# A change to a kernel

A Trainium2 kernel in raw Bass. Each change is traced through the code before it is run; then its result is given, and at the end why.

## The inputs

From the reference program:

~~~python
D_MODEL = 1024
BATCH = 1
SEQ = 256
DEPTH = 2
CHUNK = 64
MEM_LEN = 256
Q_BLOCK = 128
N_MIXERS = 2
DA_HEADS = 6
DA_HEAD_DIM = 64
DA_WIDTH = DA_HEADS * 2 * DA_HEAD_DIM
HG_HEADS = 6
HG_KEY_DIM = 128
HG_VAL_DIM = 128
HG_KEY_WIDTH = HG_HEADS * HG_KEY_DIM
HG_VAL_WIDTH = HG_HEADS * HG_VAL_DIM
MEM_HEADS = 4
MEM_HEAD_DIM = 64
MEM_WIDTH = MEM_HEADS * MEM_HEAD_DIM
MIX_WIDTH = DA_WIDTH + MEM_WIDTH
D_FF_DENSE = 2816
N_EXPERTS = 8
TOP_K = 2
D_FF_EXPERT = 3584
EPS = 1e-6
MASK_VALUE = -1e30
N_A = (DEPTH + 1) // 2
N_B = DEPTH // 2
F32 = jnp.float32
HEAD_DIM = 64
N_ATTN_HEADS = 8
N_KV_GROUPS = 2
GQA_RATIO = N_ATTN_HEADS // N_KV_GROUPS
ATTN_WIDTH = N_ATTN_HEADS * HEAD_DIM
N_MLP_GROUPS = 8
MLP_WIDTH = N_MLP_GROUPS * HEAD_DIM
MIX_WIDTH_2 = ATTN_WIDTH + MLP_WIDTH
KV_WIDTH = N_KV_GROUPS * HEAD_DIM
N_BRANCH = 3
GATE_WIDTH = N_ATTN_HEADS * N_BRANCH
IN_SIZES = [ATTN_WIDTH] + [KV_WIDTH] * 6 + [GATE_WIDTH, MLP_WIDTH, MLP_WIDTH]
ROT_DIM = HEAD_DIM // 4
def setup_inputs(seed=0):
    out = dict(first_inputs(seed))
    for name, value in second_inputs(seed + 1).items():
        if name != "x":
            out[name + "_2"] = value
    return out
def setup_inputs(seed=0):
    import zlib
    import numpy as np
    out = dict(_drawn_inputs(seed))
    spreads = {}
    factors = {'a_lam_q2': 2.778,
     'a_subln': 4.889,
     'a_mem_norm': 8.0,
     'b_norm_mix': 3.702,
     'b_out_norm': 7.601,
     'b_mem_norm': 8.0,
     'dense_norm': 3.977,
     'cmp_b1_2': 3.639,
     'gmlp_ln_g_2': 4.85,
     'gmlp_ln_b_2': 22.62,
     'ple_norm_g_2': 7.289,
     'moe_norm': 8.0}
    for name, (base, spread) in spreads.items():
        noise = np.random.default_rng([zlib.crc32(name.encode()), seed]).standard_normal(out[name].shape)
        drawn = base * np.exp(spread * noise) if base else spread * noise
        out[name] = __import__('jax').numpy.asarray(drawn.astype(out[name].dtype))
    for name, factor in factors.items():
        out[name] = (out[name] * factor).astype(out[name].dtype)
    return out
~~~

## The kernel

This version passes the check below. Parts that the changes do not touch are left out, as marked.

~~~python
import numpy as np
import concourse.bass as bass
from concourse import mybir
from concourse.alu_op_type import AluOpType as ALU
F32 = mybir.dt.float32
F32R = mybir.dt.float32r
I32 = mybir.dt.int32
U8 = mybir.dt.uint8
U32 = mybir.dt.uint32
ACT = mybir.ActivationFunctionType
AX_X = mybir.AxisListType.X
P = 128
S = 256
TT = S // P
D = 1024
KT = D // P
EPS = 1e-6
NEG = -1e30
FAR = 1e32
HEADS = 6
MEM_HEADS = 4
HD = 64
CH = 64
LAM_INIT = 0.8 - 0.6 * float(np.exp(-0.3 * 0))
SLOPES = [float(np.float32(2.0 ** (-8.0 * (h + 1) / HEADS))) for h in range(HEADS)]
FF = 2816
FE = 3584
NE = 8
TURN = 4
POOL_SHARE = 768
CAP = P
NH2 = 8
GROUPS = 2
NC = 15
CSTR = 16
PAIRS = 16
GW = 24
ETILES = FE // P
DENSE_AT = NE * ETILES
FFCOLS = 2 * D + D
SLOT = FFCOLS + 8
class Line:
    alone = None
    def __init__(self, nc, name, eng=None, step=1):
        self.nc, self.eng, self.step = nc, eng, step
        self.sem = nc.alloc_semaphore(name)
        self.reset()
    def reset(self):
        self.count, self.terms, self.seen = 0, (), {}
    def wait(self, *marks):
        for line, value, terms in marks:
            key = (line, terms)
            if self.seen.get(key, 0) >= value:
                continue
            self.seen[key] = value
            for loop, per_turn in terms:
                value = loop.index * per_turn + value
            self.eng.wait_ge(line.sem, value)
            if self.alone is not None and terms:
                self.eng.sem_inc(self.alone, 1)
    def mark(self, inst):
        inst.then_inc(self.sem, self.step)
        self.count += self.step
        return (self, self.count, self.terms)
    def __call__(self, marks, fn, *args, **kw):
        self.wait(*marks)
        return self.mark(fn(*args, **kw))
    def now(self):
        return (self, self.count, self.terms)
    def at(self, n):
        return (self, self.count + n * self.step, self.terms)
class Turns:
    met = None
    def __init__(self, nc, n, lines, per):
        self.nc, self.n, self.lines, self.per = nc, n, lines, per
        self.fori = nc.Fori(0, n)
    def __enter__(self):
        if any(q.terms for q in self.lines):
            for q in {q.eng: q for q in self.lines if q.eng is not None}.values():
                q.eng.sem_inc(self.met, 1)
        i = self.index = self.fori.__enter__()
        self.start = {q: q.count for q in self.lines}
        for q in self.lines:
            k = self.per.get(q, 0)
            q.terms += ((self, k),) if k else ()
            q.seen = {}
        return i
    def __exit__(self, *exc):
        for q in self.lines:
            k = self.per.get(q, 0)
            if exc[0] is None:
                assert q.count - self.start[q] == k, (q.sem.name, q.count - self.start[q], k)
            q.count = self.start[q] + self.n * k
            q.terms = q.terms[:-1] if k else q.terms
            q.seen = {}
        return self.fori.__exit__(*exc)
def before(mark):
    line, value, terms = mark
    assert value - terms[-1][1] > 0, (line.sem.name, value, terms)
    return (line, value - terms[-1][1], terms)
class Bank:
    def __init__(self, ap):
        self.ap, self.free = ap, ()
class Ring:
    def __init__(self, nc, sp, W, lines, split):
        self.nc, self.sp, self.W, self.lines, self.split = nc, sp, W, lines, split
        self.reset()
    def reset(self, slot_free=(), parts_free=()):
        self.free = [slot_free] * len(self.lines)
        self.parts_free = [parts_free] * 2
        self.sources, self.arrival, self.ready = [], {}, {}
        self.loaded = self.released = self.taken = 0
    def plan(self, sources, raw=False):
        self.sources += [(s, raw) for s in sources]
        self._fill()
    def _fill(self):
        n = len(self.lines)
        while self.loaded < len(self.sources) and self.loaded < self.released + n:
            k = self.loaded % n
            src = self.sources[self.loaded][0]
            self.sp.wait(*self.free[k])
            self.arrival[self.loaded] = self.lines[k].mark(
                self.nc.sync.dma_start(self.W[:, k, 0:src.shape[-1]], src))
            self.loaded += 1
    def _split(self, c):
        if c < len(self.sources) and not self.sources[c][1] and c not in self.ready:
            k = c % len(self.lines)
            width = self.sources[c][0].shape[-1]
            parity = c % 2
            made, read = self.split(self.W[:, k, :], width, parity, (self.arrival[c],), self.parts_free[parity])
            self.free[k] = read
            self.ready[c] = (parity, made)
            self.released = c + 1
            self._fill()
    def take(self):
        c = self.taken
        self._split(c)
        self.taken += 1
        return self.ready[c]
    def taken_by(self, mark):
        self.parts_free[(self.taken - 1) % 2] = (mark,)
        self._split(self.taken)
    def take_raw(self):
        c = self.taken
        self.taken += 1
        return self.W[:, c % len(self.lines), :], self.arrival[c]
    def taken_raw_by(self, mark):
        self.free[(self.taken - 1) % len(self.lines)] = (mark,)
        self.released = self.taken
        self._fill()
        self._split(self.taken)
def program(nc, dr, out):
    vec, act_e, pe_e, pool_e, sync = nc.vector, nc.scalar, nc.tensor, nc.gpsimd, nc.sync
    V = Line(nc, "vector_done", vec)
    A = Line(nc, "scalar_done", act_e)
    T = Line(nc, "tensor_done", pe_e)
    G = Line(nc, "gpsimd_done", pool_e)
    SP = Line(nc, "sync_done", sync)
    Turns.met = nc.alloc_semaphore("loop_entered")
    SP.alone = Turns.met
    AS = Line(nc, "high_part_split", act_e)
    VS = Line(nc, "low_part_split", vec)
    GS = Line(nc, "low_part_split_gpsimd", pool_e)
    TF = Line(nc, "ff_tensor_done", pe_e)
    VF = Line(nc, "ff_vector_done", vec)
    AF = Line(nc, "ff_scalar_done", act_e)
    VG = Line(nc, "gather_vector_done", vec)
    slots = [Line(nc, f"slot{k}_loaded", step=16) for k in range(TURN)]
    const_in = Line(nc, "constants_loaded", step=16)
    SEEDED = (TF, VF, AF, AS, VS, GS)
    mem_in = Line(nc, "memory_loaded", step=16)
    layer_in = Line(nc, "layer_loaded", step=16)
    stored = Line(nc, "result_stored", step=16)
    lines = [V, A, T, G, SP, AS, VS, GS, TF, VF, AF, VG, *slots, const_in, mem_in, layer_in]
    def seed():
        for q in SEEDED:
            q.eng.sem_inc(q.sem, 64)
            q.count += 64
    seed()
    def sb(name, shape, dt=F32):
        return nc.alloc_sbuf_tensor(name, shape, dt)
    X = sb("residual", [P, TT, D])
    HT = sb("hidden_columns", [P, KT, S])
    XN = sb("normalised_rows", [P, TT, D])
    HH = sb("hidden_columns_high", [P, KT, S], F32R)
    HL = sb("hidden_columns_low", [P, KT, S], F32R)
    KVB = sb("memory_keys_values_b", [P, 4, S])
    WH = sb("weights_high", [P, 2, 2 * D], F32R)
    WL = sb("weights_low", [P, 2, 2 * D], F32R)
    DH = sb("down_weights_high", [P, 2, D], F32R)
    DL = sb("down_weights_low", [P, 2, D], F32R)
    W = sb("weight_ring", [P, TURN, SLOT])
    AH = sb("gated_columns_high", [P, 2, S], F32R)
    AL = sb("gated_columns_low", [P, 2, S], F32R)
    GC = sb("gated_columns", [P, 2, S])
    SG = sb("silu_columns", [P, 2, S])
    IDENT = sb("identity", [P, P])
    DIST = sb("distance", [P, 384])
    CAUS = sb("causal", [P, 384])
    LEVEL = sb("level_masks", [P, 8, P], U8)
    RESET = sb("chunk_reset", [P, S])
    TRIL = sb("keep_lower", [P, P])
    ROPE = sb("rope", [P, TT, 16])
    CROPE = sb("rope_compressed", [NC, 16])
    CMPA = sb("compressed_mask_add", [P, TT, NC])
    CMPK = sb("compressed_mask_keep", [P, TT, NC])
    IOTA = sb("expert_numbers", [P, NE])
    PLACE = sb("place_numbers", [P, CAP])
    ONES = sb("ones", [P, P])
    GAINS = sb("gains", [P, 7, KT])
    SMALL = sb("small_parameters", [P, 10])
    LBL = sb("bound_logits", [P, HEADS])
    ROUT = sb("router", [P, KT, NE])
    FING = sb("row_gain", [P, D])
    ST = sb("statistics", [P, 160])
    STI = sb("indices", [P, 16], U32)
    ARENA = sb("arena", [P, 11264])
    PS = nc.alloc_psum_tensor("banks", [P, 8, 512], F32)
    banks = [Bank(PS[:, b, :]) for b in range(8)]
    def f32(ap):
        return ap.bitcast(F32)
    def split_part(raw, high, low, n, share, arrived, free):
        AS.wait(*arrived)
        VS.wait(*arrived)
        h = AS(free, act_e.copy, high[:, 0:n], raw[:, 0:n])
        v = VS((h, *free), vec.tensor_tensor, low[:, 0:n - share], raw[:, 0:n - share], f32(high[:, 0:n - share]),
               ALU.subtract)
        if not share:
            return (h, v)
        GS.wait(*arrived)
        g = GS((h, *free), pool_e.tensor_tensor, low[:, n - share:n], raw[:, n - share:n],
               f32(high[:, n - share:n]), ALU.subtract)
        return (h, v, g)
    def split_chunk(raw, width, parity, arrived, free):
        made = split_part(raw, WH[:, parity, :], WL[:, parity, :], width, 0, arrived, free)
        return made, made
    ring = Ring(nc, SP, W, slots, split_chunk)
    def product(to, lh, ll, rh, rl, first, last):
        pe_e.matmul(to, lh, rh, start=first, stop=False)
        pe_e.matmul(to, lh, rl, start=False, stop=False)
        return pe_e.matmul(to, ll, rh, start=False, stop=last)
    used = [0]
    def room(*shape):
        n = int(np.prod(shape))
        a, used[0] = used[0], used[0] + n
        assert used[0] <= 11264, used[0]
        ap = ARENA[:, a:a + n]
        if len(shape) == 2:
            ap = ap.rearrange("p (a b) -> p a b", a=shape[0])
        if len(shape) == 3:
            ap = ap.rearrange("p (a b c) -> p a b c", a=shape[0], b=shape[1])
        return ap
    stat_used = [0]
    def stat(n=1):
        if stat_used[0] + n > 160:
            stat_used[0] = 0
        a = stat_used[0]
        stat_used[0] += n
        return ST[:, a:a + n]
    def spread(ap, n):
        return ap.unsqueeze(2).broadcast_to([ap.shape[0], ap.shape[1], n])
    def root(ssq, n, width, ready):
        m = V(ready, vec.tensor_scalar, ssq, ssq, 1.0 / width, EPS, ALU.mult, ALU.add)
        m = A((m,), act_e.activation, ssq, ssq, ACT.Sqrt)
        return V((m,), vec.reciprocal, ssq, ssq)
    def turn(src, n, gain, dst, ready, free=()):
        marks, k = [], 0
# ... lines 268 to 289 left out
        return tuple(marks[-8:])
    def rms_scale(src, dst, width, ready, free=()):
        ssq = stat(TT)
        marks = []
        for t in range(TT):
            marks.append(A((*ready, *free), act_e.activation, dst[:, t, :], src[:, t, :], ACT.Square,
                           accum_out=ssq[:, t:t + 1]))
        r = root(ssq, TT, width, tuple(marks))
        return tuple(A((r,), act_e.activation, dst[:, t, :], src[:, t, :], ACT.Copy, scale=ssq[:, t:t + 1])
                     for t in range(TT))
    def norm_columns(src, gain, dst, ready, free=()):
        m = rms_scale(src, XN, D, ready, (T.now(), V.now()))
        return turn(lambda t, c: XN[:, t, c * P:(c + 1) * P], KT, gain, dst, m, free)
    bank_turn = [0]
    def next_bank():
        bank_turn[0] += 1
        return banks[4 + bank_turn[0] % 4]
# ... lines 307 to 326 left out
    def copy_to(dst, scale=1.0, func=ACT.Copy):
        def go(c, seen, m):
            return (A((m,), act_e.activation, dst[:, 2 * c:2 * c + 2, :], seen, func, scale=scale),)
        return go
    def copy_rows(dst, scale=1.0, func=ACT.Copy):
        def go(c, seen, m):
            return (A((m,), act_e.activation, dst[:, :, c * 256:(c + 1) * 256], seen, func, scale=scale),)
        return go
    def add_rows(dst):
        def go(c, seen, m):
            part = dst[:, :, c * 256:(c + 1) * 256]
            return (V((m,), vec.tensor_tensor, part, part, seen, ALU.add),)
        return go
    TRI = [(0, P, 0), (1, S, P)]
    FULL = [(0, S, 0), (1, S, S)]
    def attend(heads, segs, q_of, k_of, v_of, prepare, finish, ready, bufs, vw, keys=P, keep=None, maps=1):
        ncol = max(c + n for _, n, c in segs)
        P_, PT = bufs
        state = {}
        def scores(h):
            got = []
            for m in range(maps):
                bank = banks[(h * maps + m) % 4]
                T.wait(*ready, *bank.free)
                for q, n, c in segs:
                    last = pe_e.matmul(bank.ap[:, c:c + n], q_of(h, m, q), k_of(h, m, n), start=True, stop=True)
                got.append((bank, T.mark(last)))
            state[h] = got
# ... lines 355 to 443 left out
    KVA = room(4, S)
    MT = room(KT, S)
    LEVEL4 = room(8, P).bitcast(I32)
    for dst, name in ((X, "x"), (IDENT, "ident"), (DIST, "dist"), (CAUS, "causal"), (LEVEL4, "levels"),
                      (RESET, "reset"), (TRIL, "tri"), (ROPE, "rope"), (CROPE, "crope"), (CMPA, "cmp_add"),
                      (CMPK, "cmp_keep"), (IOTA, "iota"), (PLACE, "place"), (GAINS, "gains"), (SMALL, "small"), (LBL, "b_lb_logits"),
                      (ROUT, "moe_router")):
        const_in.mark(act_e.dma_start(dst if name == "levels" else dst[:], dr[name]))
    consts = const_in.now()
    mem_in.mark(act_e.dma_start(XN[:], dr["mem"]))
    ring.plan([dr[w][c] for w in ("a_w_mem_kv", "b_w_mem_kv") for c in range(2)]
              + [dr["a_w_in"][c] for c in range(10)] + [dr["a_w_out"][c] for c in range(4)])
    ones = V((), vec.memset, ONES[:, :], 1.0)
    for q in (V, A, T, G):
        q.wait(consts)
    V((), vec.tensor_copy, LEVEL[:, :, :], LEVEL4)
    g_amix, g_amem, g_bmix, g_bmem, g_dense, g_moe = (GAINS[:, i, :] for i in range(6))
    LAM = sb("lambda", [P, 1])[:, :]
    prod = stat(2)
# ... lines 463 to 471 left out
    GA = sb("gain_a", [P, KT])[:, :]
    GB = sb("gain_b", [P, KT])[:, :]
# ... lines 474 to 477 left out
    LB = sb("bound", [P, HEADS])[:, :]
    OMLB = sb("one_less_bound", [P, HEADS])[:, :]
# ... lines 480 to 484 left out
    lb_ready = V((m,), vec.tensor_scalar, OMLB, LB, -1.0, 1.0, ALU.mult, ALU.add)
    m = tuple(A((mem_in.now(),), act_e.activation, HT[:, 4 * t:4 * t + 4, :].rearrange("p a b -> p (a b)"),
                XN[:, t, :], ACT.Square, accum_out=ST[:, 150 + t:151 + t]) for t in range(TT))
    r = root(ST[:, 150:152], TT, D, m)
# ... lines 489 to 500 left out
    def mixer_memory(kv, qm, O, ready, bufs):
        kT, v = kv[:, 0:2, :], kv[:, 2:4, :]
        def rows_of(h):
            return slice(64 * (h % 2), 64 * (h % 2) + 64)
        def finish(h, seen, tot, m):
            return V((m,), vec.tensor_tensor, O[:, :, 768 + h * HD:768 + (h + 1) * HD], seen, spread(tot, HD),
                     ALU.mult)
        return attend(MEM_HEADS, FULL, lambda h, m, q: qm[rows_of(h), h // 2, q * P:(q + 1) * P],
                      lambda h, m, n: kT[rows_of(h), h // 2, 0:n], lambda h, i: v[:, i, h * HD:(h + 1) * HD],
                      None, finish, (*memory_kv, *ready), bufs, HD)
    def head_norm(O, ready):
        heads = O[:, :, 0:768]
        ssq = stat(TT * HEADS)
        for t in range(TT):
            sq = A(ready, act_e.activation, XN[:, t, 0:768], heads[:, t, :], ACT.Square)
        sq = V((sq,), vec.tensor_reduce, ssq.rearrange("p (t h) -> p t h", t=TT),
               XN[:, :, 0:768].rearrange("p t (h e) -> p t h e", h=HEADS), AX_X, ALU.add)
        r = root(ssq, 12, P, (sq,))
        for t in range(TT):
            part = heads[:, t, :].rearrange("p (h e) -> p h e", h=HEADS)
            r2 = V((r,), vec.tensor_tensor, part, part, spread(ssq[:, t * HEADS:(t + 1) * HEADS], P), ALU.mult)
        return r2
# ... lines 523 to 525 left out
    O = room(TT, D)
# ... lines 527 to 531 left out
    def half(m):
        return slice(64 * m, 64 * m + 64)
    def with_distance(h, mine, raw, ready):
        return V(ready, vec.scalar_tensor_tensor, mine, DIST[:, :], -SLOPES[h], raw, ALU.mult, ALU.add)
    def diff_out(h, seen, tot, m):
        return A((m,), act_e.copy, O[:, :, h * P:(h + 1) * P], seen)
# ... lines 538 to 545 left out
    def start_anew():
        nc.all_engine_barrier()
        for q in lines:
            pool_e.sem_clear(q.sem)
            q.reset()
        nc.all_engine_barrier()
        ring.reset()
        for b in banks:
            b.free = ()
        seed()
    class Swiglu:
        vector_ops, scalar_ops = 3, 1
        def __call__(self, ff, j, gate, up, made):
            w, b = ff.width, j % 2
            a = AF((made, ff.tile_done(j - 2)), act_e.activation, SG[:, b, 0:w], gate, ACT.Silu)
            return self.parts(ff, j, a, SG[:, b, 0:w], up, ())
        def parts(self, ff, j, a, one, other, ready):
            w, b = ff.width, j % 2
            v = VF((a, *ready, ff.tile_done(j - 2)), vec.tensor_tensor, GC[:, b, 0:w], one, other, ALU.mult)
            v = VF((v, ff.down_done(j - 2)), vec.tensor_copy, AH[:, b, 0:w], GC[:, b, 0:w])
            return VF((v,), vec.tensor_tensor, AL[:, b, 0:w], GC[:, b, 0:w], f32(AH[:, b, 0:w]), ALU.subtract)
    class Conv(Swiglu):
        vector_ops, scalar_ops = 9, 1
        def __call__(self, ff, j, gate, up, made):
            c = W[:, j % TURN, FFCOLS:FFCOLS + 8]
            VF.wait(made, ff.tile_done(j - 1))
            done = []
            for i, src in enumerate((gate, up)):
                k, buf = c[:, 4 * i:4 * i + 4], CV[:, i, :]
                v = VF((), vec.tensor_scalar, buf, src, k[:, 2:3], k[:, 3:4], ALU.mult, ALU.add)
                v = VF((v,), vec.scalar_tensor_tensor, buf[:, 1:S], src[:, 0:S - 1], k[:, 1:2], buf[:, 1:S],
                       ALU.mult, ALU.add)
                done.append(VF((v,), vec.scalar_tensor_tensor, buf[:, 2:S], src[:, 0:S - 2], k[:, 0:1],
                               buf[:, 2:S], ALU.mult, ALU.add))
            a = AF((done[0], ff.tile_done(j - 2)), act_e.activation, SG[:, j % 2, :], CV[:, 0, :], ACT.Silu)
            return self.parts(ff, j, a, SG[:, j % 2, :], CV[:, 1, :], (done[1],))
    class Chunks:
        def __init__(self, ap, first, width=FFCOLS):
            self.ap, self.first, self.width = ap, first, width
        def __call__(self, n):
            at = self.first + n
            if isinstance(at, int):
                return self.ap[at]
            return self.ap[bass.ds(at, 1)].rearrange("o p n -> (o p) n")
    def fold_rows(dst):
        def go(m):
            for t in range(TT):
                VF((m,), vec.tensor_tensor, dst[:, t, :], dst[:, t, :],
                   PS[:, 2 * t:2 * t + 2, :].rearrange("p a b -> p (a b)"), ALU.add)
        go.ops = TT
        return go
    class FeedForward:
        def __init__(self, chunks, width, gate_tile, fold):
            self.chunks, self.width, self.gate_tile, self.fold = chunks, width, gate_tile, fold
            v = gate_tile.vector_ops
            self.per = {TF: 2 * TURN, VF: v * TURN + fold.ops, AF: gate_tile.scalar_ops * TURN,
                        VS: 2 * TURN, AS: 2 * TURN, GS: TURN, **{q: 16 for q in slots}}
            self.places = {"gate_up": (TF, lambda j: 2 * j if j else 1),
                           "down": (TF, lambda j: 2 * j + 3 if j < TURN - 1 else 2 * TURN),
                           "tile": (VF, lambda j: v * (j + 1)),
                           "split_down": (VS, lambda j: 2 * j + 2),
                           "split_gate_up_gpsimd": (GS, lambda j: j if j else TURN)}
        def at(self, kind, j):
            if j >= 0:
                return self.marks[kind, j]
            line, place = self.places[kind]
            return (line, self.start[line] - self.per[line] + place(j + TURN), line.terms)
        def tile_done(self, j):
            return self.at("tile", j)
        def down_done(self, j):
            return self.at("down", j)
        def begin(self, first=0):
            SP.wait(*[m for marks in ring.free for m in marks])
            self.load(0, first)
            for q in (VS, AS, GS):
                q.wait(*ring.parts_free[0], *ring.parts_free[1])
            self.split_gate_up(0, slots[0].now(), ())
        def load(self, j, tile):
            slots[j % TURN].mark(sync.dma_start(W[:, j % TURN, 0:self.chunks.width], self.chunks(tile)))
        def split_gate_up(self, j, arrived, free):
            return split_part(W[:, j % TURN, 0:2 * D], WH[:, j % 2, :], WL[:, j % 2, :], 2 * D, POOL_SHARE,
                              (arrived,), free)
        def split_down(self, j, free):
            return split_part(W[:, j % TURN, 2 * D:3 * D], DH[:, j % 2, :], DL[:, j % 2, :], D, 0, (), free)[1]
        def tiles(self, n, first, more):
            self.n, self.marks = n, {}
            self.start = {q: q.count for q in (TF, VF, VS, GS)}
            split = {0: (VS.now(), GS.now())}
            for j in range(n):
                if j + 1 < n or more:
                    tile = first + j + 1
                    if not isinstance(tile, int):
                        tile = sync.snap(tile)
                    SP.wait(self.at("split_down", j + 1 - TURN),
                            self.at("split_gate_up_gpsimd", j + 1 - TURN) if j + 1 < TURN else split[0][1],
                            self.tile_done(j + 1 - TURN))
                    self.load(j + 1, tile)
                    split[j + 1] = self.split_gate_up(j + 1, slots[(j + 1) % TURN].now(),
                                                      (self.at("gate_up", j - 1),))
                    self.marks["split_gate_up_gpsimd", j + 1] = split[j + 1][-1]
                self.marks["split_down", j] = self.split_down(j, (self.down_done(j - 2),))
                self.gate_up(j, split[j])
                if j:
                    self.down(j - 1)
            self.down(n - 1)
            self.fold(TF.now())
        def gate_up(self, j, split):
            w = self.width
            bank = banks[4 + j % 2]
            wh, wl = (x[:, j % 2, :].rearrange("p (k n) -> p k n", k=KT) for x in (WH, WL))
            TF.wait(*split, self.tile_done(j - 2))
            for h in range(2):
                for i in range(KT):
                    last = product(bank.ap[:, h * 256:h * 256 + w], wh[:, i, h * P:(h + 1) * P],
                                   wl[:, i, h * P:(h + 1) * P], HH[:, i, 0:w], HL[:, i, 0:w], i == 0, i == KT - 1)
            made = self.marks["gate_up", j] = TF.mark(last)
            self.marks["tile", j] = self.gate_tile(self, j, bank.ap[:, 0:w], bank.ap[:, 256:256 + w], made)
        def down(self, j):
            TF.wait(self.at("split_down", j), self.tile_done(j))
            if j == 0:
                TF.wait((VF, self.start[VF], VF.terms))
            for t in range(self.width // P):
                cut = slice(t * P, (t + 1) * P)
                for h in range(2):
                    cols = slice(h * 512, (h + 1) * 512)
                    last = product(banks[2 * t + h].ap, AH[:, j % 2, cut], AL[:, j % 2, cut], DH[:, j % 2, cols],
                                   DL[:, j % 2, cols], j == 0, j == self.n - 1)
            self.marks["down", j] = TF.mark(last)
        def turns(self, n, first=0):
            with Turns(nc, n, lines, self.per) as i:
                self.tiles(TURN, first + i * TURN, True)
        def run(self, tiles, ready):
            TF.wait(*ready)
            VF.wait(*ready)
            for b in banks:
                TF.wait(*b.free)
            self.turns(tiles // TURN)
            if tiles % TURN:
                self.tiles(tiles % TURN, tiles // TURN * TURN, False)
            return self.end()
        def end(self):
            done = TF.now(), VF.now(), AF.now(), VS.now(), AS.now(), GS.now()
            for b in banks:
                b.free = done
            ring.reset((VS.now(), GS.now(), VF.now()), (TF.now(),))
            return done
    class GatheredFeedForward(FeedForward):
        def __init__(self, chunks, fold):
            super().__init__(chunks, CAP, Swiglu(), fold)
            self.per.update({TF: 3 * TURN, VF: 2 * TURN + fold.ops, AF: 2 * TURN})
            n = TURN
            self.places.update({
                "gate_up": (TF, lambda j: (1, 2)[j] if j < 2 else 3 * j - 2),
                "turned": (TF, lambda j: 3 if j == 0 else 3 * j + 2 if j < n - 1 else 3 * n - 2),
                "down": (TF, lambda j: 3 * j + 6 if j < n - 2 else 3 * n - (n - 1 - j)),
                "multiplied": (VF, lambda j: 2 * j if j else 1),
                "tile": (VF, lambda j: 2 * j + 3 if j < n - 1 else 2 * n),
                "split_down": (VS, lambda j: 2 * j + 3 if j < n - 1 else 2 * n)})
        def tiles(self, n, first, more):
            self.n, self.marks = n, {}
            self.start = {q: q.count for q in (TF, VF, VS, GS)}
            split = {0: (VS.now(), GS.now())}
            for j in range(n):
                tile = sync.snap(first + j + 1)
                SP.wait(self.at("split_down", j + 1 - TURN),
                        self.at("split_gate_up_gpsimd", j + 1 - TURN) if j + 1 < TURN else split[0][1])
                self.load(j + 1, tile)
                split[j + 1] = self.split_gate_up(j + 1, slots[(j + 1) % TURN].now(), (self.at("gate_up", j - 1),))
                self.marks["split_gate_up_gpsimd", j + 1] = split[j + 1][-1]
                if j:
                    self.marks["split_down", j - 1] = self.split_down(j - 1, (self.down_done(j - 3),))
                self.gate_up(j, split[j])
                if j:
                    self.turn_tile(j - 1)
                if j > 1:
                    self.down(j - 2)
            self.marks["split_down", n - 1] = self.split_down(n - 1, (self.down_done(n - 3),))
            self.turn_tile(n - 1)
            self.down(n - 2)
            self.down(n - 1)
            for (kind, j), mark in self.marks.items():
                if kind in self.places and kind != "split_gate_up_gpsimd":
                    line, place = self.places[kind]
                    assert mark[1] == self.start[line] + place(j), (kind, j)
            self.fold(TF.now())
        def gate_up(self, j, split):
            bank, b = banks[4 + j % 2], j % 2
            wh, wl = (x[:, b, :].rearrange("p (k n) -> p k n", k=KT) for x in (WH, WL))
            TF.wait(*split, self.tile_done(j - 2))
            for i in range(KT):
                last = product(bank.ap[:, 0:2 * P], HH[:, i, 0:CAP], HL[:, i, 0:CAP], wh[:, i, :], wl[:, i, :],
                               i == 0, i == KT - 1)
            made = self.marks["gate_up", j] = TF.mark(last)
            a = AF((made, self.at("multiplied", j - 2)), act_e.activation, SG[:, b, 0:P], bank.ap[:, 0:P], ACT.Silu)
            self.marks["multiplied", j] = VF((a, self.at("turned", j - 2)), vec.tensor_tensor, GC[:, b, 0:P],
                                             SG[:, b, 0:P], bank.ap[:, P:2 * P], ALU.mult)
        def turn_tile(self, j):
            b = j % 2
            to = banks[4 + b].ap[:, 2 * P:3 * P]
            turned = self.marks["turned", j] = TF((self.at("multiplied", j),), pe_e.transpose, to, GC[:, b, 0:P],
                                                  IDENT[:, :])
            h = AF((turned, self.down_done(j - 2)), act_e.copy, AH[:, b, 0:CAP], to)
            self.marks["tile", j] = VF((h,), vec.tensor_tensor, AL[:, b, 0:CAP], to, f32(AH[:, b, 0:CAP]),
                                       ALU.subtract)
# ... lines 750 to 758 left out
    QK = HT[:, 0:HEADS, :]
    AIN = room(HEADS, TT, P)
    ACR = FING[:, 0:HEADS * P].rearrange("p (h n) -> p h n", h=HEADS)
    O = XN
    mq = project(3, h_ready, copy_to(qT), "columns")
    def forget(c, seen, m):
        a = A((m,), act_e.activation, F_[:, 2 * c:2 * c + 2, :], seen, ACT.Sigmoid)
        b = A((m,), act_e.activation, kT[:, 2 * c:2 * c + 2, :], seen, ACT.Sigmoid, scale=-1.0)
        return (b,)
# ... lines 768 to 802 left out
        def cut(ap):
            return ap.rearrange("p h (b s n) -> p (h b) s n", s=2, n=n)
# ... lines 805 to 819 left out
    def chunk(ap, c):
        return ap[:, :, c * CH:(c + 1) * CH]
    def wide(ap):
        return ap.broadcast_to([P, HEADS, CH])
# ... lines 824 to 841 left out
        bank.free = (A((mc,), act_e.copy, ACR[:, h0:h0 + w, :],
                       bank.ap[:, 0:w * P].rearrange("p (h n) -> p h n", h=w)),)
# ... lines 844 to 858 left out
    SQ = QK.rearrange("p h n -> p (h n)").rearrange("p (t n) -> p t n", t=TT)
# ... lines 860 to 877 left out
    PICK, PICKT, YA, HE = room(TT, CAP), room(TT, P), room(D), room(KT, CAP)
    SEL, RANK, COMB = room(TT, NE + 1), room(TT, NE + 1), room(TT, NE + 1)
    SHIFT = room(TT)
    COUNT = sb("expert_counts", [P, NE + 1], I32)
    def fold_expert(m):
        VF((m,), vec.tensor_tensor, YA, YA, PS[:, 0:2, :].rearrange("p a b -> p (a b)"), ALU.add)
    fold_expert.ops = 1
# ... lines 885 to 900 left out
        bank.free = (m,)
# ... lines 902 to 930 left out
    def pick(e, rank, free):
        V.wait(*free)
        for t in range(TT):
            m = V((), vec.tensor_scalar, PICK[:, t, :], PLACE[:, :], rank(t), SEL[:, t, bass.ds(e, 1)],
                  ALU.is_equal, ALU.mult)
        return m
    def gather(picked):
        for b in range(2):
            bank = banks[2 + b]
            T.wait(picked, *bank.free)
            for c in range(4):
                for t in range(TT):
                    last = pe_e.matmul(bank.ap[:, c * CAP:(c + 1) * CAP], XN[:, t, (4 * b + c) * P:(4 * b + c + 1) * P],
                                       PICK[:, t, :], start=t == 0, stop=t == 1)
            m = T.mark(last)
            part = slice(4 * b, 4 * b + 4)
            m = VG((m,), vec.tensor_tensor, HE[:, part, :], bank.ap.rearrange("p (c n) -> p c n", c=4),
                   spread(g_moe[:, part], CAP), ALU.mult)
            bank.free = (m,)
            h = A((m, TF.now()), act_e.copy, HH[:, part, 0:CAP], HE[:, part, :])
            VG((h, TF.now()), vec.tensor_tensor, HL[:, part, 0:CAP], HE[:, part, :], f32(HH[:, part, 0:CAP]),
               ALU.subtract)
    def turn_pick(picked):
        T.wait(picked, *banks[6].free)
        for t in range(TT):
            last = pe_e.transpose(banks[6].ap[:, t * P:(t + 1) * P], PICK[:, t, :], IDENT[:, :])
        m = T.mark(last)
        banks[6].free = (A((m, T.now()), act_e.copy, PICKT, banks[6].ap[:, 0:TT * P].rearrange("p (t n) -> p t n", t=TT)),)
    def scatter(e):
        T.wait(VF.now(), A.now())
        for k, (t, h) in enumerate(((0, 0), (0, 1), (1, 0), (1, 1))):
            bank = banks[(6, 2, 3, 7)[k]]
            T.wait(*bank.free)
            m = T((), pe_e.matmul, bank.ap, PICKT[:, t, :], YA[:, h * 512:(h + 1) * 512], start=True, stop=True)
            part = X[:, t, h * 512:(h + 1) * 512]
            bank.free = (V((m,), vec.scalar_tensor_tensor, part, bank.ap, COMB[:, t, bass.ds(e, 1)], part, ALU.mult,
                           ALU.add),)
    def empty_sum():
        return V((T.now(),), vec.memset, YA, 0.0)
    TF.wait(ranked)
    for b in banks:
        TF.wait(*b.free)
        V.wait(*b.free)
    picked = pick(0, lambda t: RANK[:, t, 0:1], (ranked,))
    gather(picked)
    turn_pick(picked)
    ETURNS = ETILES // TURN
    once = {T: 7, V: 7, VG: 4, A: 3}
    with Turns(nc, NE, lines, {**once, **{q: ETURNS * k for q, k in experts.per.items()}}) as e:
        for b in banks:
            b.free = ()
        TF.wait(VG.now())
        VF.wait(empty_sum())
        picked = pick(e + 1, lambda t: RANK[:, t, bass.ds(e + 1, 1)], (T.now(),))
        T.wait(V.now())
        experts.turns(ETURNS, e * ETILES)
        gather(picked)
        scatter(e)
        turn_pick(picked)
    V.wait(layer_in.now())
    nc.all_engine_barrier()
    with nc.If(nc.values_load(COUNT[0:1, NE:NE + 1], min_val=0, max_val=S) > CAP):
        with nc.Fori(0, NE) as e:
            with nc.If(nc.values_load(COUNT[0:1, bass.ds(e, 1)], min_val=0, max_val=S) > CAP):
                start_anew()
                experts.begin(e * ETILES)
                for t in range(TT):
                    m = V((), vec.tensor_scalar, SHIFT[:, t:t + 1], RANK[:, t, bass.ds(e, 1)], float(-CAP), None, ALU.add)
                picked = pick(e, lambda t: SHIFT[:, t:t + 1], (m,))
                gather(picked)
                turn_pick(picked)
                TF.wait(VG.now())
                VF.wait(empty_sum())
                experts.turns(ETURNS, e * ETILES)
                scatter(e)
                SP.wait(VS.now(), GS.now())
    start_anew()
    m = rms_scale(X, XN, D, (), ())
    for t in range(TT):
        m2 = V(m, vec.tensor_tensor, X[:, t, :], XN[:, t, :], FING[:, :], ALU.mult)
    NL = 2
    PL = sb("layer_columns", [P, 536])
    B2 = sb("compressed_bias", [NC, 2, HD])
    with nc.Fori(0, NL) as layer:
        start_anew()
        def of_layer(name, c=0, n=1):
            return dr[name][bass.ds(layer * n + c, 1)].rearrange("o p n -> (o p) n")
        used[0] = 0
        ZQK, ZV, ZC = room(TT, 768), room(TT, 256), room(TT, 256)
        SPARE = XN[:, :, :].rearrange("p a b -> p (a b)")
        ZD = SPARE[:, 0:1024].rearrange("p (a b) -> p a b", a=TT)
        ZT = SPARE[:, 1024:2048].rearrange("p (a b) -> p a b", a=4)
        FL, HC = room(2, GROUPS * NC, PAIRS), room(2, 2, GROUPS * NC)
        KVC, KCT, QKT = room(4 * HD)[0:NC], room(NC), room(6, S)
        MX, VV, WS, LN = room(TT, D), room(TT, 512), room(8, P), room(2, 512)
        GT = room(TT, GW)
        CV = ARENA[:, 0:512].rearrange("p (a b) -> p a b", a=2)
        PLT = ARENA[:, 512:1024].rearrange("p (a b) -> p a b", a=2)
        buf = [SPARE[:, 512 * i:512 * (i + 1)] for i in range(4)]
        p_bufs = [buf[0].unsqueeze(1), buf[1].unsqueeze(1)], [buf[2], buf[3]]
        for dst, src in ((PL[:, :], of_layer("layer_columns")),
# ... lines 1032 to 1034 left out
                         (FING[:, :], of_layer("post_mix_g").broadcast_to([P, D]))):
            layer_in.mark(act_e.dma_start(dst, src))
        params = layer_in.now()
        ring.plan([of_layer("w_in", c, 9) for c in range(9)])
        ring.plan([of_layer("cmp_w1", c, 4) for c in range(4)], raw=True)
# ... lines 1040 to 1049 left out
        def evac_qk(c, seen, m):
            return (A((m,), act_e.activation, ZQK[:, :, c * 256:(c + 1) * 256], seen, ACT.Copy,
                      scale=HD ** -0.5 if c < 2 else 1.0),)
# ... lines 1053 to 1068 left out
        RT = VV[:, 0, 0:384]
# ... lines 1070 to 1096 left out
        bank.free = (gates,)
# ... lines 1098 to 1130 left out
        bank.free = (m,)
        RT = HT[:, 0:2, :].rearrange("p a b -> p (a b)")[:, 0:384]
# ... lines 1133 to 1137 left out
        bank.free = (kct_ready,)
        def add_mask(mask):
            def go(h, mine, raw, ready):
                return V(ready, vec.tensor_tensor, mine, raw, mask, ALU.add)
            return go
        V.wait(gates)
        def branch(br):
            def finish(h, seen, tot, m):
                o = MX[:, :, h * HD:(h + 1) * HD]
                w = stat(TT)
                g = V((m,), vec.tensor_tensor, w, tot, GT[:, :, 3 * h + br], ALU.mult)
                if br == 0:
                    return V((g,), vec.tensor_tensor, o, seen, spread(w, HD), ALU.mult)
                for t in range(TT):
                    g = V((g,), vec.scalar_tensor_tensor, o[:, t, :], seen[:, t, :], w[:, t:t + 1], o[:, t, :],
                          ALU.mult, ALU.add)
                return g
            return finish
        def query(h, m, q):
            return QKT[half(h // 4), h % 4, q * P:(q + 1) * P]
# ... lines 1158 to 1163 left out
            def value(h, i, br=br):
                c = ((br - 1) * GROUPS + h // 4) * HD
                return ZV[:, i, c:c + HD]
# ... lines 1167 to 1206 left out
        def add_normed(gain, ready):
            m = rms_scale(XN, MX, D, ready, (T.now(), V.now()))
            for t in range(TT):
                v = V((m[t],), vec.tensor_tensor, MX[:, t, :], MX[:, t, :], gain, ALU.mult)
                v = V((v,), vec.tensor_tensor, X[:, t, :], X[:, t, :], MX[:, t, :], ALU.add)
            return v
# ... lines 1213 to 1222 left out
        p_in = layer_in.mark(act_e.dma_start(PLT.rearrange("p a b -> p (a b)"), of_layer("p_columns")))
        V.wait(layer_in.now())
        x_ready = add_normed(FING[:, :], done)
        h_ready = norm_columns(X, g_ple, HT, (x_ready,), (x_ready,))
        w, arrived = ring.take_raw()
        w = w[:, 0:2 * D].rearrange("p (k n) -> p k n", k=2)
        T.wait(arrived, layer_in.now())
        for b in banks[0:4]:
            T.wait(*b.free)
# ... lines 1232 to 1239 left out
        for t in range(TT):
            v = V((*gm, ple), vec.tensor_tensor, MX[:, t, :], MX[:, t, :],
                  PS[:, 2 * t:2 * t + 2, :].rearrange("p a b -> p (a b)"), ALU.mult)
            v = V((v,), vec.tensor_tensor, X[:, t, :], X[:, t, :], MX[:, t, :], ALU.add)
    stored.mark(sync_wait_store(SP, (V.now(),), sync, out, X))
    sync.wait_ge(stored.sem, stored.count)
def sync_wait_store(SP, ready, sync, out, X):
    SP.wait(*ready)
    return sync.dma_start(out, X[:])
def constants():
# ... lines 1250 to 1252 left out
    def tri(a):
        return np.concatenate([a[0:P, 0:P], a[P:S, :]], axis=1).astype(f)
# ... lines 1255 to 1262 left out
    def rope(pos):
        ang = pos.astype(f)[:, None] * inv[None, :]
        return np.concatenate([np.cos(ang), np.sin(ang)], axis=1).astype(f)
# ... lines 1266 to 1273 left out
def chunked(w, n=256):
    K, N = w.shape
    return w.reshape(K // P, P, N // n, n).transpose(2, 1, 0, 3).reshape(N // n, P, K // P * n)
def columns(g):
    return g.reshape(-1, P).T
def rows(a):
    return a.reshape(TT, P, -1).transpose(1, 0, 2)
def ff_chunks(gate_up, down, extra=None):
    F = down.shape[0]
    gu = gate_up.reshape(KT, P, 2, F // P, P).transpose(3, 1, 0, 2, 4).reshape(F // P, P, 2 * D)
    parts = [gu, down.reshape(F // P, P, D)]
    if extra is not None:
        parts.append(extra)
    return np.concatenate(parts, axis=2)
def lay_out(a):
    L = {"x": rows(a["x"][0]), "mem": rows(a["mem"][0])}
# ... lines 1290 to 1309 left out
    NLAY = a["w_in_2"].shape[0]
# ... lines 1311 to 1344 left out
def kernel(**inputs):
# ... lines 1346 to 1349 left out
    for name, a in {**lay_out({k: np.asarray(v) for k, v in inputs.items()}), **constants()}.items():
        a = np.ascontiguousarray(a)
        arrays[f"in_{name}"] = a
        dr[name] = nc.dram_tensor(f"in_{name}", a.shape, mybir.dt.from_np(a.dtype), kind="ExternalInput").ap()
    out = nc.dram_tensor("out_rows", (P, TT, D), F32, kind="ExternalOutput").ap()
# ... lines 1355 to 1358 left out
~~~

## The check

Each version is built for the chip and then run in the instruction-level simulator with its race detector on. The run must end, and the outputs must be finite and agree with the reference within bounds. A version can fail by a data race, a semaphore race, a deadlock, NaN or inf, wrong values, a read of memory that it has not written, or a refusal by the build. The simulator fills memory that was never written with NaN and refuses most reads of bytes that still belong to an earlier tile.

## Change 1, to the kernel above

~~~diff
--- before.py
+++ after.py
@@ -166,12 +166,13 @@
     AF = Line(nc, "ff_scalar_done", act_e)
     VG = Line(nc, "gather_vector_done", vec)
     slots = [Line(nc, f"slot{k}_loaded", step=16) for k in range(TURN)]
+    down_slots = [Line(nc, f"down_slot{k}_loaded", step=16) for k in range(TURN)]
     const_in = Line(nc, "constants_loaded", step=16)
     SEEDED = (TF, VF, AF, AS, VS, GS)
     mem_in = Line(nc, "memory_loaded", step=16)
     layer_in = Line(nc, "layer_loaded", step=16)
     stored = Line(nc, "result_stored", step=16)
-    lines = [V, A, T, G, SP, AS, VS, GS, TF, VF, AF, VG, *slots, const_in, mem_in, layer_in]
+    lines = [V, A, T, G, SP, AS, VS, GS, TF, VF, AF, VG, *slots, *down_slots, const_in, mem_in, layer_in]
     def seed():
         for q in SEEDED:
             q.eng.sem_inc(q.sem, 64)
@@ -182,6 +183,7 @@
     X = sb("residual", [P, TT, D])
     HT = sb("hidden_columns", [P, KT, S])
     XN = sb("normalised_rows", [P, TT, D])
+    DUMMY = sb("nothing", [P, 1])[:, :]
     HH = sb("hidden_columns_high", [P, KT, S], F32R)
     HL = sb("hidden_columns_low", [P, KT, S], F32R)
     KVB = sb("memory_keys_values_b", [P, 4, S])
@@ -453,6 +455,7 @@
     mem_in.mark(act_e.dma_start(XN[:], dr["mem"]))
     ring.plan([dr[w][c] for w in ("a_w_mem_kv", "b_w_mem_kv") for c in range(2)]
               + [dr["a_w_in"][c] for c in range(10)] + [dr["a_w_out"][c] for c in range(4)])
+    A.wait(V((), vec.memset, DUMMY, 0.0))
     ones = V((), vec.memset, ONES[:, :], 1.0)
     for q in (V, A, T, G):
         q.wait(consts)
@@ -598,11 +601,12 @@
         def __init__(self, chunks, width, gate_tile, fold):
             self.chunks, self.width, self.gate_tile, self.fold = chunks, width, gate_tile, fold
             v = gate_tile.vector_ops
-            self.per = {TF: 2 * TURN, VF: v * TURN + fold.ops, AF: gate_tile.scalar_ops * TURN,
-                        VS: 2 * TURN, AS: 2 * TURN, GS: TURN, **{q: 16 for q in slots}}
+            self.per = {TF: 2 * TURN, VF: v * TURN + fold.ops, AF: gate_tile.scalar_ops * TURN + 1,
+                        VS: 2 * TURN, AS: 2 * TURN, GS: TURN, **{q: 16 for q in (*slots, *down_slots)}}
             self.places = {"gate_up": (TF, lambda j: 2 * j if j else 1),
                            "down": (TF, lambda j: 2 * j + 3 if j < TURN - 1 else 2 * TURN),
                            "tile": (VF, lambda j: v * (j + 1)),
+                           "split_gate_up": (VS, lambda j: 2 * j - 1),
                            "split_down": (VS, lambda j: 2 * j + 2),
                            "split_gate_up_gpsimd": (GS, lambda j: j if j else TURN)}
         def at(self, kind, j):
@@ -617,32 +621,43 @@
         def begin(self, first=0):
             SP.wait(*[m for marks in ring.free for m in marks])
             self.load(0, first)
+            self.load_down(0, first)
             for q in (VS, AS, GS):
                 q.wait(*ring.parts_free[0], *ring.parts_free[1])
             self.split_gate_up(0, slots[0].now(), ())
         def load(self, j, tile):
-            slots[j % TURN].mark(sync.dma_start(W[:, j % TURN, 0:self.chunks.width], self.chunks(tile)))
+            slots[j % TURN].mark(sync.dma_start(W[:, j % TURN, 0:2 * D], self.chunks(tile)[:, 0:2 * D]))
+        def load_down(self, j, tile):
+            n = self.chunks.width
+            down_slots[j % TURN].mark(sync.dma_start(W[:, j % TURN, 2 * D:n], self.chunks(tile)[:, 2 * D:n]))
+        def load_next(self, j, first, split):
+            tile = first + j + 1
+            if not isinstance(tile, int):
+                tile = sync.snap(tile)
+            old = j + 1 - TURN
+            SP.wait(self.at("split_gate_up", old) if old < 0 else split[0][0],
+                    self.at("split_gate_up_gpsimd", old) if old < 0 else split[0][1])
+            self.load(j + 1, tile)
+            SP.wait(self.at("split_down", old), self.tile_done(old))
+            self.load_down(j + 1, tile)
+            split[j + 1] = self.split_gate_up(j + 1, slots[(j + 1) % TURN].now(), (self.at("gate_up", j - 1),))
+            self.down_arrival[j + 1] = down_slots[(j + 1) % TURN].now()
+            self.marks["split_gate_up", j + 1] = split[j + 1][1]
+            self.marks["split_gate_up_gpsimd", j + 1] = split[j + 1][2]
         def split_gate_up(self, j, arrived, free):
             return split_part(W[:, j % TURN, 0:2 * D], WH[:, j % 2, :], WL[:, j % 2, :], 2 * D, POOL_SHARE,
                               (arrived,), free)
         def split_down(self, j, free):
-            return split_part(W[:, j % TURN, 2 * D:3 * D], DH[:, j % 2, :], DL[:, j % 2, :], D, 0, (), free)[1]
+            return split_part(W[:, j % TURN, 2 * D:3 * D], DH[:, j % 2, :], DL[:, j % 2, :], D, 0,
+                              (self.down_arrival[j],), free)[1]
         def tiles(self, n, first, more):
             self.n, self.marks = n, {}
             self.start = {q: q.count for q in (TF, VF, VS, GS)}
-            split = {0: (VS.now(), GS.now())}
+            split, self.down_arrival = {0: (VS.now(), GS.now())}, {0: down_slots[0].now()}
+            AF((), act_e.activation, DUMMY, DUMMY, ACT.Silu)
             for j in range(n):
                 if j + 1 < n or more:
-                    tile = first + j + 1
-                    if not isinstance(tile, int):
-                        tile = sync.snap(tile)
-                    SP.wait(self.at("split_down", j + 1 - TURN),
-                            self.at("split_gate_up_gpsimd", j + 1 - TURN) if j + 1 < TURN else split[0][1],
-                            self.tile_done(j + 1 - TURN))
-                    self.load(j + 1, tile)
-                    split[j + 1] = self.split_gate_up(j + 1, slots[(j + 1) % TURN].now(),
-                                                      (self.at("gate_up", j - 1),))
-                    self.marks["split_gate_up_gpsimd", j + 1] = split[j + 1][-1]
+                    self.load_next(j, first, split)
                 self.marks["split_down", j] = self.split_down(j, (self.down_done(j - 2),))
                 self.gate_up(j, split[j])
                 if j:
@@ -692,7 +707,7 @@
     class GatheredFeedForward(FeedForward):
         def __init__(self, chunks, fold):
             super().__init__(chunks, CAP, Swiglu(), fold)
-            self.per.update({TF: 3 * TURN, VF: 2 * TURN + fold.ops, AF: 2 * TURN})
+            self.per.update({TF: 3 * TURN, VF: 2 * TURN + fold.ops, AF: 2 * TURN + 1})
             n = TURN
             self.places.update({
                 "gate_up": (TF, lambda j: (1, 2)[j] if j < 2 else 3 * j - 2),
@@ -700,18 +715,15 @@
                 "down": (TF, lambda j: 3 * j + 6 if j < n - 2 else 3 * n - (n - 1 - j)),
                 "multiplied": (VF, lambda j: 2 * j if j else 1),
                 "tile": (VF, lambda j: 2 * j + 3 if j < n - 1 else 2 * n),
+                "split_gate_up": (VS, lambda j: j if j < 2 else 2 * j - 2),
                 "split_down": (VS, lambda j: 2 * j + 3 if j < n - 1 else 2 * n)})
         def tiles(self, n, first, more):
             self.n, self.marks = n, {}
             self.start = {q: q.count for q in (TF, VF, VS, GS)}
-            split = {0: (VS.now(), GS.now())}
+            split, self.down_arrival = {0: (VS.now(), GS.now())}, {0: down_slots[0].now()}
+            AF((), act_e.activation, DUMMY, DUMMY, ACT.Silu)
             for j in range(n):
-                tile = sync.snap(first + j + 1)
-                SP.wait(self.at("split_down", j + 1 - TURN),
-                        self.at("split_gate_up_gpsimd", j + 1 - TURN) if j + 1 < TURN else split[0][1])
-                self.load(j + 1, tile)
-                split[j + 1] = self.split_gate_up(j + 1, slots[(j + 1) % TURN].now(), (self.at("gate_up", j - 1),))
-                self.marks["split_gate_up_gpsimd", j + 1] = split[j + 1][-1]
+                self.load_next(j, first, split)
                 if j:
                     self.marks["split_down", j - 1] = self.split_down(j - 1, (self.down_done(j - 3),))
                 self.gate_up(j, split[j])
@@ -987,6 +999,7 @@
         gather(picked)
         scatter(e)
         turn_pick(picked)
+    A.wait(down_slots[0].now())
     V.wait(layer_in.now())
     nc.all_engine_barrier()
     with nc.If(nc.values_load(COUNT[0:1, NE:NE + 1], min_val=0, max_val=S) > CAP):
@@ -1004,6 +1017,7 @@
                 experts.turns(ETURNS, e * ETILES)
                 scatter(e)
                 SP.wait(VS.now(), GS.now())
+                A.wait(down_slots[0].now())
     start_anew()
     m = rms_scale(X, XN, D, (), ())
     for t in range(TT):
~~~

### Trace

1. The diff, hunk by hunk.
 - Four new semaphores `down_slots`, also added to `lines`.
 - A new SBUF buffer `DUMMY`, [P, 1].
 - A `V` memset of it, with `A` waiting.
 - `per`: AF grows by 1 and `down_slots` get 16 each. `places` gains "split_gate_up".
 - `load` is cut to columns 0:2D, `load_down` carries 2D:width, and `load_next` replaces the old wait/load block. `split_down` now waits for `down_arrival[j]`.
 - Both `tiles` issue a dummy Silu on AF.
 - The gathered form gets its own AF total and its own "split_gate_up" place.
 - `A.wait(down_slots[0].now())` is added after the expert loop and in the overflow branch.

2. Space. Printed allocations per partition: the five 8 KiB buffers 40960, KVB 4096, WH and WL 32768, DH and DL 16384, W 4·3080·4 = 49280, AH/AL/GC/SG 8192. That makes 151680. IDENT, DIST, CAUS, LEVEL, RESET and TRIL add 6144; ROPE through ROUT without FING add 2032; FING 4096; ST and STI 704; ARENA 45056. Running total 209712. LAM, GA, GB, LB, OMLB and COUNT add 152; PL and B2 add 2656: 212520. Rounding each to 32 bytes adds about 120, and DUMMY at most 32: 212672 against about 212,800. Roughly 100 to 200 bytes are left. Further allocations in omitted lines cannot be seen. What is printed fits.

3. Does the AF total match? Dense turn: 1 dummy + 4 Silu = 5, and `scalar_ops * TURN + 1` = 5. Gathered: 1 + 4 Silu + 4 copies = 9, and `2 * TURN + 1` = 9. The outer loop multiplies `experts.per` by ETURNS = 7, so AF gives 63 and each down slot 112. AF has no entry in `places`; its marks are returned directly. The exit assertion holds.

4. Is DUMMY written before its read? `A.wait(V((), vec.memset, DUMMY, 0.0))` makes the Scalar queue wait once, and AF uses that same queue. The next question is the in-place read of the previous dummy's output, since the queue alone does not make such a read safe. In a gathered turn, Silu(2) waits for `multiplied`(0), and that VF op waited for Silu(0), whose AF count lies above the dummy's. ScalarE is strict FIFO, so the dummy has finished. Dense: Silu(2) waits for tile(0), with the same chain. The next turn's dummy comes after both.

5. Dense VS order in a turn, offsets from start: gate/up(1)=1, down(0)=2, gate/up(2)=3, down(1)=4, gate/up(3)=5, down(2)=6, gate/up(4)=7, down(3)=8. `2 * j - 1` gives 1, 3, 5 for indices 1 to 3. At j=0, old=-3 looks up index 1, the former tile of slot 1. At j=1 and 2 it looks up 2 and 3. At j=3, old=0 and `split[0][0]` is VS at the turn's start, which covers the splitting of tile 0 (either in `begin` or as gate/up(4) of the last turn). All exact or stronger.

6. Gathered VS order: gate/up(1)=1, gate/up(2)=2, down(0)=3, gate/up(3)=4, down(1)=5, gate/up(4)=6, down(2)=7, down(3)=8. `j if j < 2 else 2 * j - 2` gives 1, 2, 4, and 6 for j=4. The loop that asserts every mark against its place therefore accepts indices 1 to 4. The newly added `tile_done(old)` uses VF places 3, 5, 7, 8; VF runs mult0=1, mult1=2, tile0=3, mult2=4, tile1=5, mult3=6, tile2=7, tile3=8, fold=9. At j=3 `marks["tile", 0]` exists since `turn_tile(0)` ran at j=1, and `marks["split_down", 0]` too.

7. Can `load(j+1)` overwrite bytes still being read, now that it waits for neither split_down nor tile? Columns 0:2D are read by AS (copy), VS and GS. VS waits for h, so the VS mark covers AS, and the GS mark covers gpsimd. The Conv parameters sit at FFCOLS and up, outside this range. The DMA therefore overlaps only readers of 2D and above.

8. Can `load_down(j+1)` overwrite live bytes? It waits for `split_down`(old), covering the copy through h, and `tile_done(old)`, covering the Conv reads of `W[:, j % TURN, FFCOLS:FFCOLS + 8]`. On the first trip `begin` waited for every entry of `ring.free`.

9. Does Conv read its parameters before they land? They now come with the down DMA, while `VF.wait(made, ...)` only reaches the gate/up DMA. However, `self.marks["split_down", j] = self.split_down(...)` is issued before `self.gate_up(j, split[j])`. Inside it, `VS.wait(*arrived)` puts a wait for `down_slots[j % TURN]` on the vector queue. VF is that same queue, and Conv's reads follow the wait. This holds for j=0 too, through `down_arrival[0]`.

10. Arrival values. `begin` brings down slot 0 to c=16 (on a fresh count). In turn i `down_slots[0].now()` gives 16 + 16i. Turn 0 loads tile 4 at j=3, raising the count to 32, and turn 1 waits for 32. Slots 1 to 3 are loaded and awaited within one turn: 16 + 16i after the load. For the dense tail, tiles(2): five turns put slot 0 at 96, awaited by split_down(0); slot 1 is loaded at j=0 and awaited by split_down(1). Nothing is left in flight with 22 tiles.

11. Can two DMAs share one semaphore unresolved? A second load on down slot k is issued only after split_down of the old tile, past both the AS and VS waits. A second load on `slots[k]` waits for VS and GS marks, which follow all three waits. The skill's rule of one semaphore per in-flight slot is kept, as the halves have separate ones.

12. Deadlock? Sync issues load(j+1), then load_down(j+1), the latter after split_down(j-3) and tile(j-3). On the Scalar queue split_down(j) comes before Silu(j) and waits for load_down(j), which needs tile(j-4) only. At j=3 of the gathered form load_down(4) needs down(0) and tile(0), neither depending on load 4. No cycle. `seen` skips only smaller or equal values on a monotone semaphore (j=1: 3 under 6's predecessor 4), which is sound.

13. Prefetch left over at the end. After the experts, gate/up of the extra tile is awaited by its split; its down half by nobody in the loop. `A.wait(down_slots[0].now())` before `all_engine_barrier` closes that for the clears in `start_anew` and for the ring's rewrite of W. The overflow branch has the same wait after `scatter(e)`, before another `start_anew` can clear. On exit counts are 16 + 7·16 = 128 there, matching.

14. Operand forms. `self.chunks(tile)[:, 2 * D:n]` slices a 2-D view; both widths match the SBUF side (1024 or 1032 columns). `split[0]` keeps two entries and later ones three, indexed [1] and [2] as VS and GS.

15. Weighing. No fault was found. The riskiest new access is Conv's read of parameters now delivered by the down DMA; `VS.wait(*arrived)` on the shared vector queue closes it. Residual doubt lies in tight space and omitted lines. The forecast is a pass.

Verdict before the run: it passes the check (chance of passing: 88 in 100).

### Result

The version passed the check.

## Why change 1 passed

A near version failed with a semaphore race:

~~~text
SemaphoreRace: Pool (I-6463) clears semaphore 117:down_slot0_loaded from 1008 to 0 but is not ordered after these increments of it, which may then land after it:
  SP (I-5215) (incremented it to 1008)
~~~

From that version to this one:

~~~diff
--- before.py
+++ after.py
@@ -1000,4 +1000,5 @@
         scatter(e)
         turn_pick(picked)
+    A.wait(down_slots[0].now())
     V.wait(layer_in.now())
     nc.all_engine_barrier()
@@ -1017,4 +1018,5 @@
                 scatter(e)
                 SP.wait(VS.now(), GS.now())
+                A.wait(down_slots[0].now())
     start_anew()
     m = rms_scale(X, XN, D, (), ())
~~~

The easiest break is the down half of the tile prefetched past the last expert. In the last turn `load_next` issues `load_down` for slot 0. The gate/up half is awaited by its own split, but the down half would be awaited by `split_down(0)` of a turn that never comes. `start_anew` then runs `pool_e.sem_clear(q.sem)`, and `down_slots` are in `lines`. The rule, from the message, is that a clear must be ordered after every earlier increment of that semaphore. `A.wait(down_slots[0].now())` holds the Scalar queue for the full count before `nc.all_engine_barrier()`, so every later clear follows it.

The near version lacks that wait, and its message names `down_slot0_loaded` at 1008. The value fits: dense `begin` and five turns give 6 increments, expert `begin` and 8·7 turns give 57, and 63·16 = 1008. So SP (I-5215) is likely that last `load_down`. Which `start_anew` holds I-6463 is not named. The second added wait guards the overflow branch, where the count would be 16 + 7·16 = 128; the message says nothing of it, and its removal alone was not run.

Before the change one DMA brought the whole tile, so the splits' wait for `slots[0]` covered it.

On a chip. No chip run of this version is shown, and a pass in the simulator leaves that open.

The trace in hindsight. The forecast was right. Step 13 decided it: the down half is awaited "by nobody in the loop", and the added wait orders it before the clears.

Step 6 says the loop "asserts every mark against its place"; it skips `split_gate_up_gpsimd`. Step 12 says load_down(j) "needs tile(j-4) only"; it also waits for `split_down` of j-4, and "load_down(4) needs down(0)" should read `split_down` of 0. Its claim that split_down(j) comes before Silu(j) on the Scalar queue holds for the dense form only: the gathered `tiles` issues `self.split_down(j - 1, ...)` just before `self.gate_up(j, split[j])`, so there split_down(j) follows Silu(j). The acyclic conclusion survives.

Step 2's sum, 212672 against about 212,800, recounts but assumes 32-byte rounding and leaves omitted allocations open. The pass settles that doubt for the build. Step 15 ranked the Conv read as riskiest, though the near version broke at step 13's place.

To carry over. When one prefetching DMA is split into two with separate semaphores, check that each half of the last, unused prefetch is still awaited before the semaphores are cleared, since a wait on the half issued first does not cover the half issued after it.
